# A change to a kernel

A Trainium2 kernel in raw Bass. Each change is traced through the code before it is run; then its result is given, and at the end why.

## The inputs

From the reference program:

~~~python
D_MODEL = 1024
BATCH = 1
SEQ = 512
DEPTH = 2
GRID_W = 64
CTX_LEN = 256
D_MIX = D_MODEL
BRANCH_W = D_MIX // 2
A_HEADS = 8
A_QK = BRANCH_W // (2 * A_HEADS)
A_V = 2 * A_QK
CONV_W = 3
C_HEADS = 8
C_HEAD_DIM = BRANCH_W // C_HEADS
NA_KH = 8
NA_KW = 16
D_GROUPS = 8
D_GROUP_W = BRANCH_W // D_GROUPS
Q_BLOCK = 128
ROPE_BASE = 10000.0
EPS = 1e-6
N_EVEN = (DEPTH + 1) // 2
N_ODD = DEPTH // 2
EVEN_IN = 8 * BRANCH_W
ODD_IN = 6 * BRANCH_W
N_MIXERS = 2
N_ATTN_LAYERS = (DEPTH + 1) // 2
N_SGU_LAYERS = DEPTH // 2
N_HEADS = 16
N_KV_HEADS = 4
HEAD_DIM = 64
Q_PER_KV = N_HEADS // N_KV_HEADS
WINDOW = 128
BLOCK = 128
Q_DIM = N_HEADS * HEAD_DIM
KV_DIM = N_KV_HEADS * HEAD_DIM
QKV_DIM = Q_DIM + 2 * KV_DIM
ALIBI_MAX_BIAS = 8.0
CHUNK = 128
SGU_HALF = 3 * D_MODEL
N_SGU_GROUPS = 8
SGU_GROUP_DIM = SGU_HALF // N_SGU_GROUPS
D_FF = 2816
CONV_WIDTH = 3
_drawn_inputs = setup_inputs
def setup_inputs(seed=0):
    out = dict(first_inputs(seed))
    for name, value in second_inputs(seed + 1).items():
        if name != "x":
            out[name + "_2"] = value
    return out
def setup_inputs(seed=0):
    import zlib
    import numpy as np
    out = dict(_drawn_inputs(seed))
    spreads = {}
    factors = {'lam_a': 8.0,
     'rpb_c': 6.061,
     'sgu_ln_g_2': 4.099,
     'sgu_ln_b_2': 8.0,
     'sgu_b_s_2': 2.931,
     'ffn_conv_b_2': 3.935}
    for name, (base, spread) in spreads.items():
        noise = np.random.default_rng([zlib.crc32(name.encode()), seed]).standard_normal(out[name].shape)
        drawn = base * np.exp(spread * noise) if base else spread * noise
        out[name] = __import__('jax').numpy.asarray(drawn.astype(out[name].dtype))
    for name, factor in factors.items():
        out[name] = (out[name] * factor).astype(out[name].dtype)
    return out
~~~

## The kernel

This version passes the check below. Parts that the changes do not touch are left out, as marked.

~~~python
import math
from contextlib import ExitStack
import numpy as np
import concourse.bass as bass
from concourse import mybir
from concourse.alu_op_type import AluOpType as ALU
ACT = mybir.ActivationFunctionType
AX = mybir.AxisListType.X
F32 = mybir.dt.float32
F32R = mybir.dt.float32r
ds = bass.ds
P = 128
# ... lines 13 to 15 left out
TA = TX + TC
# ... lines 17 to 30 left out
def _params():
    at = 0
    for name, n in (("b_mod", 48), ("pre", 16), ("post", 16), ("conv_b", 12), ("subln", 1),
                    ("mix_pre", 16), ("mix_post", 16), ("ffn_pre", 16), ("ffn_post", 16),
                    ("b_qkv", 10), ("b_o", 8), ("cw0", 2 * FT), ("cw1", 2 * FT), ("cw2", 2 * FT),
                    ("cb", 2 * FT), ("ln_g", ST), ("ln_b", ST), ("cond", 16), ("b_v", 256),
                    ("sinks", 16), ("lam", 128), ("pick", 2)):
        PARAMS[name] = (at, n)
        at += n
    return at
N_PARAMS = _params()
PHASES = [("even", 16, 2048),
          ("out0", 4, 2048), ("odd", 12, 2048), ("out1", 4, 2048), ("qkv", 6, 2048),
          ("wo", 4, 2048), ("ffn0_in", 22, 2048), ("ffn0_out", 16, 1408),
          ("sgu_v", 12, 2048), ("sgu_u", 12, 2048), ("sgu_out", 16, 1536),
# ... lines 46 to 52 stand in the diff
    WIDTH_OF += [_w] * _n
N_PANELS = len(WIDTH_OF)
def build_kernel(nc, dram, out):
    with ExitStack() as ctx:
        def sem(name):
            return ctx.enter_context(nc.semaphore(name))
        def sb(name, shape):
            return ctx.enter_context(nc.sbuf_tensor(name, shape, F32))
        work_at = (nc.sbuf_base + 31) // 32 * 32
        sb("work", [P, WORK])
        x = sb("x", [P, KT, TX])
        whi = sb("whi", [P, RING, 2048])
        ring_at = (nc.sbuf_base + 31) // 32 * 32
# ... lines 66 to 70 left out
        wave = sb("wave", [P, 2, 512])
# ... lines 72 to 91 left out
        mraw = nc.alloc_sbuf_tensor_at("mraw", [P, 2048], F32, offset=late_at)
# ... lines 93 to 95 left out
        ps = ctx.enter_context(nc.psum_tensor("ps", [P, 8, 512], F32))
        def place(name, at, shape, dtype=F32):
            return nc.alloc_sbuf_tensor_at(name, [P, *shape], dtype, offset=work_at + 4 * at)
        def parts(name, at, shape):
            return place(name, at, shape, F32R)
        def par(name, i, n=1):
            return pc[:, ds(PARAMS[name][0] + i, n)]
        h1hi, h1lo = parts("h1hi", 0, [KT, TA]), parts("h1lo", 6144, [KT, TA])
        cx = place("ctx", 12288, [KT, TC])
        A0 = 14336
        eq, ek = place("eq", A0, [4, TA]), place("ek", A0 + 3072, [4, TA])
        ev = place("ev", A0 + 6144, [6, 512])
        hwide, esq = place("hwide", A0 + 3072, [4, 6, P]), place("esq", A0, [4, TA])
        eql, ekl = parts("eql", A0, [4, TA]), parts("ekl", A0 + 3072, [4, TA])
        ega, eob, eot = (place(k, A0 + 9216 + i * 3072, [4, TA]) for i, k in enumerate(("ega", "eob", "eot")))
        zpad = place("zpad", A0 + 15360, [776])
        ycv = place("ycv", A0 + 16200, [776])
# ... lines 113 to 118 stand in the diff
        oprob = [place(f"oprob{i}", 8192 + i * 1536, [2, TA]) for i in range(3)]
        ept = [place(f"ept{i}", i * 768, [6, P]) for i in range(4)]
        prob = [place(f"prob{i}", 6144 + i * 1536, [2, TA]) for i in range(2)]
        prob.append(temp[:, 0:2 * TA].rearrange("p (m n) -> p m n", m=2))
        oq, ok = place("oq", A0, [4, TX]), place("ok", A0 + 2048, [4, TA])
        ov = place("ov", A0 + 5120, [6, 512])
        oql, okl = parts("oql", A0, [4, TX]), parts("okl", A0 + 2048, [4, TA])
        ogn, ogd, oud, oot = (place(k, A0 + 8192 + i * 2048, [4, TX]) for i, k in enumerate(("ogn", "ogd", "oud", "oot")))
        o1hi, o1lo = parts("o1hi", 0, [KT, TX]), parts("o1lo", 4096, [KT, TX])
        dft = place("dft", 12288, [1285])
        dft_cos, dft_sin = (dft[:, i * 514:i * 514 + 514].rearrange("p (t n) -> p t n", t=2) for i in range(2))
        dft_mid = dft[0:1, 1028:1285]
        fourx = place("fourx", 13600, [512])
        four = place("four", A0 + 16384, [2, 1024])
        fold = oot
        mirror = [place(f"mirror{i}", 2048 + i * 512, [512])[:, :] for i in range(3)]
        bias_t = [temp[:, 0:1920].rearrange("p (a r n) -> p a r n", a=2, r=15),
                  place("bias_t1", A0 + 16384, [2, 15, 64])[:, :, :, :]]
        h2hi, h2lo = parts("h2hi", 0, [KT, TX]), parts("h2lo", 4096, [KT, TX])
        gpost, final = place("gpost", 0, [D]), place("final", 1024, [4, D])
        xt_end = place("xt_end", 32256, [512])
        whole = [None, mraw[:, 0:D], mraw[:, D:2 * D], wave[:].rearrange("p a n -> p (a n)")]
        x_tok = [[xt_end[:, :], temp[:, 2048:2304], small[:, :]]] + [[whole[t][:, 0:512], whole[t][:, 512:D]] for t in range(1, 4)]
        y2, ywo = place("y2", 0, [KT, TX]), place("ywo", 8192, [KT, TX])
        mhi, mlo = parts("mhi", 8192, [ST, TX]), parts("mlo", 20480, [ST, TX])
        vtok = place("vtok", 20480, [ST, 4, P])
        sq8 = place("sq8", 8192, [8, TX])
        sk2, skd = place("sk2", 12288, [2, TX]), place("skd", 13312, [4, TX])
        sv = place("sv", 15360, [4, 256])
        alibi = place("alibi", 16384, [N_HEADS, 256])
        sprob = [place(f"sprob{i}", 20480 + i * 1024, [4, 256]) for i in range(4)]
        spt = [place(f"spt{i}", 29696 + i * 1024, [2, 512]) for i in range(2)]
        so, sqh = place("so", 25600, [8, TX]), parts("sqh", 25600, [8, TX])
        sql, skl = parts("sql", 8192, [8, TX]), parts("skl", 13312, [4, TX])
        svp = place("svp", 24576, [3, 256])
        ESTK, OSTK, SSTK = ([(FIRST[k] + 1 + i) % RING for i in range(2)] for k in ("out0", "out1", "wo"))
# ... lines 155 to 157 left out
        esb3 = parts("esb3", A0 + 15360 + 3 * TA, [TA])
# ... lines 159 to 167 left out
        tap = [place(f"tap{i}", 19456 + i * 512, [TX])[:, :] for i in range(2)]
        gel = place("gel", 31744, [TX])[:, :]
# ... lines 170 to 179 left out
        mod_rows, mod_cols = sem("mod_rows"), sem("mod_cols")
        wide_done = sem("wide_tile_done")
        cond_ready = sem("cond_ready")
        mod_ready = sem("mod_ready")
# ... lines 184 to 196 left out
        c_sq, c_acc, c_mm, c_rt = (sem(n) for n in ("ctx_squares", "ctx_added", "ctx_summed", "ctx_root"))
# ... lines 198 to 214 left out
        mod_in, mod1_in, mod_used, late_in = ([sem(f"mod_in{i}") for i in range(6)], sem("mod1_in"),
                                                sem("mod_used"), sem("late_in"))
        ea = {k: sem(f"even_{k}") for k in ("scores", "negmax", "exp", "probs", "transposed",
                                            "stack", "bank_shared", "copied", "pv", "out", "hi", "lo", "sq", "sums", "var", "root",
                                            "inverse", "spread", "normed", "mixed", "lam", "lam_exp")}
        oa = {k: sem(f"odd_{k}") for k in ("scores", "negmax", "exp", "transposed", "bank_shared",
                                           "copied", "copied_dve", "pv", "out", "hi", "lo", "bias_in", "bias",
                                           "inverse", "spread", "normed", "mixed_hi", "mixed_d", "mixed")}
        o_free = sem("odd_free")
        fo = {k: sem(f"fourier_{k}") for k in ("const", "folded", "half", "copied", "full", "out")}
        y_free = sem("out_panels_free")
        Y_AT = {"out0": 0, "out1": 4, "wo": 8, "ffn0_out": 12, "sgu_out": 20, "ffn1_out": 28}
        v_free = sem("v_copied")
        alibi_ready, dist_in = sem("alibi_ready"), sem("dist_in")
        sa = {k: sem(f"swa_{k}") for k in ("scores", "negmax", "exp", "transposed", "copied", "copied_dve", "pv", "out",
                                           "hi", "lo", "k_hi", "k_lo", "v_prev", "inverse", "spread", "scaled",
                                           "mixed_hi", "mixed")}
# ... lines 232 to 235 left out
        sg = {k: sem(f"sgu_{k}") for k in ("v", "moments", "root", "normed", "gelu", "gated",
                                           "rowsum", "ws", "rows_copied", "uhalf")}
        EVEN_UNITS = [(hp, t, a) for hp in range(4) for t in range(6) for a in range(2)]
        EVEN_MOVES = [2 if t < 4 else 1 for _, t, _ in EVEN_UNITS]
        moved = [sum(EVEN_MOVES[:u]) for u in range(len(EVEN_UNITS) + 1)]
        ROPE = [(side, j) for j in range(4) for side in range(2)]
        EV_BANK, OV_BANK = (0, 1, 4, 2, 3, 5), (0, 1, 2, 3, 4, 5)
        FOUR_BANK = (3, 4, 6, 7)
        LONG_BANK = {"ffn0_out": (2, 3, 0, 1), "sgu_out": (0, 1, 2, 3)}
        def head_sums_at(t):
            return ps[:, 2, 256:268] if t < 3 else ps[:, 6, 0:12]
        WITH_PREV = [sum(1 for v in range(u) if v % 4) for u in range(17)]
# ... lines 248 to 254 stand in the diff
        def _(sp):
            sp.dma_start(pc[:], dram["params"]).then_inc(params_in, 16)
            sp.dma_start(mats[:], dram["mats"]).then_inc(params_in, 16)
            for i in range(2):
                sp.dma_start(x[:, 4 * i:4 * i + 4, :], dram["xT"][:, 4 * i:4 * i + 4, :]).then_inc(x_in[i], 16)
            sp.dma_start(cx[:], dram["ctxT"]).then_inc(ctx_in, 16)
            def load(phase, k, n):
                if n >= RING:
                    sp.wait_ge(panel_done, n - RING + 1)
                sp.dma_start(raw[:, n % RING, 0:WIDTH_OF[n]], dram[phase][k, :, :])\
                    .then_inc(raw_loaded[n % RING], 16)
            def load_mod0(i):
                sp.dma_start(mod_w[i // 4][:, 2 * (i % 4):2 * (i % 4) + 2, :],
                             dram["mod0"][2 * i:2 * i + 2, :, :].rearrange("k p n -> p k n")).then_inc(mod_in[i], 16)
# ... lines 269 to 272 left out
            sp.wait_ge(mod_used, 8)
            for i in range(4, 6):
                load_mod0(i)
            sp.dma_start(wave[:], dram["wave"]).then_inc(consts_in, 16)
            sp.dma_start(small[:], dram["dft64"]).then_inc(consts_in, 16)
            sp.dma_start(mask64[:], dram["mask64"]).then_inc(consts_in, 16)
            for e in range(2, 16):
                load("even", e, e)
                if e in MOD1_AFTER:
                    m = MOD1_AFTER.index(e)
                    if m:
                        sp.wait_ge(mod_used, 12 + m)
                    sp.dma_start(mraw[:], dram["mod1"][m, :, :]).then_inc(mod1_in, 16)
            def build_stack(hp):
# ... lines 287 to 293 stand in the diff
                for a in range(2):
                    q, k_high, k_low = stack(hp % 2, a)
                    for m in range(2):
                        rows = slice(64 * a + 32 * m, 64 * a + 32 * m + 32)
                        for part in range(2):
                            to = slice(64 * m + 32 * part, 64 * m + 32 * part + 32)
                            sp.dma_start(q[to, :].bitcast(F32), (qhi, eql[:, hp, :])[part][rows, :].bitcast(F32)).then_inc(ea["stack"], 16)
                            sp.dma_start(k_high[to, :].bitcast(F32), khi[rows, :].bitcast(F32)).then_inc(ea["stack"], 16)
                            sp.dma_start(k_low[to, :].bitcast(F32), ekl[rows, hp, :].bitcast(F32)).then_inc(ea["stack"], 16)
            for phase, count, width in PHASES[1:]:
                p0 = FIRST[phase]
                for k in range(count):
                    n = p0 + k
                    if (phase, k) == ("out0", 1):
                        for hp in range(4):
                            build_stack(hp)
                        sp.wait_ge(ea["scores"], 36)
                    elif (phase, k) == ("out0", 2):
                        sp.wait_ge(ea["scores"], 48)
                    elif (phase, k) == ("out1", 1):
                        sp.wait_ge(oa["scores"], 8)
                    elif (phase, k) == ("out1", 2):
                        sp.wait_ge(oa["scores"], 16)
                    elif (phase, k) == ("wo", 1):
                        sp.wait_ge(sa["scores"], 16)
                    load(phase, k, n)
                    if (phase, k) == ("ffn1_out", 2):
                        sp.dma_start(gpost[:], dram["gpost"]).then_inc(late_in, 16)
# ... lines 322 to 327 stand in the diff
            sp.wait_ge(out_done, 16 * 4)
        @block.tensor
        def _(pe):
            def r(ap):
                return ap.bitcast(F32R)
            def mm3(o, lhi, llo, rhi, rlo, first, last, **kw):
                pe.matmul(o, r(lhi), r(rhi), start=first, stop=False, **kw)
                pe.matmul(o, r(lhi), r(rlo), start=False, stop=False, **kw)
                return pe.matmul(o, r(llo), r(rhi), start=False, stop=last, **kw)
            def w(n, hl, kt, width=256, at=0, cols=P):
                return (whi, wlo)[hl][:, n % RING, kt * width + at:kt * width + at + cols]
            def x_part(n, bank, j, kt, hi, lo, first, last):
                return mm3(ps[:, bank, :], w(n, 0, kt, at=j * P), w(n, 1, kt, at=j * P),
                           hi[:, kt, 0:TX], lo[:, kt, 0:TX], first, last)
            def ctx_part(n, bank, j, kt, hi, lo, first, last, **kw):
                return mm3(ps[:, bank, j * TC:(j + 1) * TC], w(n, 0, kt, at=j * P), w(n, 1, kt, at=j * P),
# ... lines 344 to 394 left out
            def third_panel(n, key):
                pe.wait_ge(split_done, n + 1)
                for j in range(2):
                    for kt in range(KT):
                        if (j, kt) == (1, 0):
                            pre_sums(key)
                        elif (j, kt) == (1, 5):
# ... lines 402 to 404 left out
            def token_part(n, bank, t, kt, hi, lo, first, last, **kw):
                o = ps[:, bank + t // 2, t % 2 * 256:t % 2 * 256 + 256]
                lhi, llo = r(hi[:, kt, t * P:(t + 1) * P]), r(lo[:, kt, t * P:(t + 1) * P])
                rhi, rlo = r(w(n, 0, kt, cols=256)), r(w(n, 1, kt, cols=256))
# ... lines 409 to 411 left out
            def token_panel(n, bank, tiles, hi, lo):
                pe.wait_ge(split_done, n + 1)
                for t in range(tiles):
                    for kt in range(KT):
                        last = token_part(n, bank, t, kt, hi, lo, kt == 0, kt == KT - 1)
                last.then_inc(panel_done, 1)
            def wide_part(n, bank, t, kt, hi, lo):
                o = ps[:, bank, :]
                lhi, llo = r(hi[:, kt, t * P:(t + 1) * P]), r(lo[:, kt, t * P:(t + 1) * P])
                rhi, rlo = r(w(n, 0, kt % 4, width=512, cols=512)), r(w(n, 1, kt % 4, width=512, cols=512))
# ... lines 422 to 424 left out
            def wide_tile(n, half, bank, t, hi, lo):
                for kt in range(4 * half, 4 * half + 4):
                    last = wide_part(n, bank, t, kt, hi, lo)
                return last
            def wide_second_half(n, banks, hi, lo):
                pe.wait_ge(split_done, n + 1)
                for t, bank in enumerate(banks):
                    last = wide_tile(n, 1, bank, t, hi, lo)
                    if t < len(banks) - 1:
                        last.then_inc(wide_done, 1)
                last.then_inc(panel_done, 1)
            def mod_panel(layer, k):
                if layer == 0:
# ... lines 438 to 445 stand in the diff
                    for g in range(4):
                        kt = 4 * half + g
                        last = pe.matmul(mod_bank(layer, k)[32 * g:32 * g + 32, :], cs[:, kt, :],
                                         panel[:, kt * 256:(kt + 1) * 256], start=half == 0, stop=half == 1)
                last.then_inc(mod_used, 1)
            def mod_columns(layer, k):
                pe.wait_ge(mod_rows, 12 * layer + k + 1)
# ... lines 453 to 459 stand in the diff
                for t in tiles:
                    done = pe.matmul(ps[:, 6, 48 + t:49 + t], tile[:, t * P:(t + 1) * P], ones[:, 0:1],
                                     start=first and t == tiles[0], stop=last, skip_group_check=True)
                return done
            def last_out_panel(n, banks, hi, lo, norm, kts=range(KT)):
                pe.wait_ge(split_done, n + 1)
                for j in range(2):
                    for i, kt in enumerate(kts):
                        if (j, i) == (1, 4):
                            acc_sums(norm)
                        last = x_part(n, banks[j], j, kt, hi, lo, i == 0, i == KT - 1)
                    if j == 0:
# ... lines 472 to 502 left out
            def ctx_spread(i):
                pe.wait_ge(c_rt, 2 * i + 2)
# ... lines 505 to 523 left out
            for g in range(4):
                mod_panel(0, 2 * g)
                if g == 2:
                    pe.wait_ge(mod_ready, 1)
                elif g == 3:
                    pe.wait_ge(mod_ready, 2)
                mod_panel(0, 2 * g + 1)
                mod_columns(0, 2 * g)
                if g == 0:
                    spread("pre0", range(6))
                mod_columns(0, 2 * g + 1)
# ... lines 535 to 542 left out
            def even_panel(e):
# ... lines 544 to 546 left out
                elif e >= 10:
                    pe.wait_ge((zed, b_free)[s], (e - 8) // 2)
                elif e in (2, 3):
# ... lines 550 to 557 left out
                elif e == 5:
# ... lines 559 to 563 left out
            for k in range(8, 12):
                mod_panel(0, k)
                mod_columns(0, k)
            for e in range(2, 16):
                if 4 <= e < 12:
                    side, j = ROPE[e - 4]
                    pe.wait_ge(e_free, 2 * side + j // 2 + 1)
                    if e > 4:
                        pe.wait_ge(rot_done, e - 4)
                    pe.matmul(ps[:, 7, :], rot, (eq, ek)[side][:, j, 0:TX], start=True, stop=True).then_inc(rot_mm, 1)
                even_panel(e)
                if e in MOD1_AFTER:
                    m = MOD1_AFTER.index(e)
                    if m == 0:
                        pe.wait_ge(mod_ready, 6)
# ... lines 579 to 586 stand in the diff
                return pe.matmul(o, q, r(wlo[:, slot, width + k_at:width + k_at + n]), start=False, stop=True)
            def even_scores(u):
                hp, t, a = EVEN_UNITS[u]
                b = 3 * (u % 2)
                if t == 0 and a == 0:
                    pe.wait_ge(ea["stack"], 384 * (hp + 1))
                if u >= 2:
                    pe.wait_ge(ea["exp"], 2 * (u - 1))
                if t == 0 and a == 0 and hp >= 2:
                    pe.wait_ge(ea["var"], hp - 1)
                def term(o, m, i, k0, n):
                    rows = slice(64 * m, 64 * m + 64)
                    q, *k = stack(hp % 2, a)
                    return pe.matmul(o, q[rows, t * P:t * P + P], k[i][rows, k0:k0 + n], start=i == 0, stop=i == 1)
# ... lines 601 to 616 left out
            def even_pv(p, half):
                hp, t, _ = EVEN_UNITS[2 * p]
                kts = (range(3 * half, 3 * half + 3), range(4 + half, 5 + half))[t >= 4]
                if half == 0:
# ... lines 621 to 623 left out
                    elif t == 0 and hp:
# ... lines 625 to 673 left out
            p0 = FIRST["out0"]
            kts0 = (4, 5, 6, 7, 0, 1, 2, 3)
            def out0_part(k, i):
# ... lines 677 to 679 left out
                pe.wait_ge(ea["mixed"], i + 1)
# ... lines 681 to 701 left out
            def out_projection(phase, norm, hi, lo, parts_made, kts=range(KT)):
                p0 = FIRST[phase]
                for k in range(4):
                    s = k % 2
                    if k >= 2:
                        pe.wait_ge(y_free, Y_AT[phase] + k - 1)
# ... lines 708 to 710 left out
                    elif k < 3:
# ... lines 712 to 714 left out
            pe.wait_ge(y_free, Y_AT["out0"] + 1)
# ... lines 716 to 718 left out
            pe.wait_ge(y_free, Y_AT["out0"] + 2)
            pe.wait_ge(n_sq, KT * NORM["post0"] + 4)
            pe.wait_ge(c_sq, CTX_SQ + 4)
            pe.wait_ge(split_done, p0 + 4)
            for j in range(2):
                for i, kt in enumerate(kts0):
                    last = x_part(p0 + 3, 2 + j, j, kt, h1hi, h1lo, i == 0, i == KT - 1)
            last.then_inc(out_half, 1)
            for i, kt in enumerate(kts0):
                ctx_part(p0 + 3, 5, 0, kt, h1hi, h1lo, i == 0, i == KT - 1)
            acc_sums("post0")
            last_sums("post0")
            for i, kt in enumerate(kts0):
# ... lines 732 to 742 stand in the diff
            feature_panel(p0 + 3, (0, 1), None, h1hi, h1lo)
            ctx_sums(1)
            pe.wait_ge(o_free, 2)
            feature_panel(p0 + 4, (2, 3), None, h1hi, h1lo, between=lambda: ctx_spread(1))
            pe.wait_ge(o_free, 3)
            feature_panel(p0 + 5, (4, 5), None, h1hi, h1lo)
            pe.wait_ge(o_free, 5)
            pe.wait_ge(c_ok, C_AT["pre1"] + KT)
            feature_panel(p0 + 6, (0, 1), 2, h1hi, h1lo)
            pe.wait_ge(o_free, 6)
            feature_panel(p0 + 7, (4, 5), 3, h1hi, h1lo)
            pe.wait_ge(split_done, p0 + 9)
# ... lines 755 to 793 left out
            def odd_scores(p):
# ... lines 795 to 800 left out
                def term(o, a, i, k0, n):
                    rows = slice(64 * a, 64 * a + 64)
                    q = (whi[rows, slot, at + t * P:at + t * P + P], oql[rows, hp, t * P:(t + 1) * P])[i == 2]
                    k = (wlo[rows, slot, at + k0:at + k0 + n], okl[rows, hp, k0:k0 + n])[i == 1]
# ... lines 805 to 819 left out
            def odd_transposes(p, group):
# ... lines 821 to 823 left out
                elif p:
# ... lines 825 to 874 left out
            for i, kt in enumerate(kts1):
# ... lines 876 to 878 left out
                pe.wait_ge(oa["mixed_d"] if i < 4 else oa["mixed"], i % 4 + 1)
# ... lines 880 to 886 left out
            pe.wait_ge(y_free, Y_AT["out1"] + 1)
            pe.wait_ge(n_sq, KT * NORM["post1"] + 2)
            last_out_panel(p0 + 3, (3, 4), o1hi, o1lo, "post1", kts1)
            pe.wait_ge(y_free, Y_AT["out1"] + 2)
# ... lines 891 to 901 left out
            def swa_scores(u):
# ... lines 903 to 910 left out
                for j in range(2):
                    for i in range(3):
                        for half in range(2):
                            rows = slice(64 * half, 64 * half + 64)
                            q = (sqh, sql)[i == 2][rows, 2 * g + j, n * P:(n + 1) * P]
                            k = skl[rows, g, keys] if i == 1 else r(whi[rows, SSTK[0], g * TX + keys.start:g * TX + keys.stop])
# ... lines 917 to 919 left out
            def swa_transposes(u):
                pe.wait_ge(sa["exp"], 4 * (u + 1))
                for kt in range(0 if u % 4 else 1, 2):
                    if kt == 0:
                        pe.wait_ge(sa["copied"], WITH_PREV[u])
                    elif u:
# ... lines 926 to 968 left out
            out_projection("wo", "mixpost0", h2hi, h2lo, sa["mixed"])
# ... lines 970 to 993 left out
            def final_out():
                p0 = FIRST["ffn1_out"]
                for p in range(FT // 2):
                    pe.wait_ge(split_done, p0 + p + 1)
                    pe.wait_ge(ff["gated"], FT + 2 * p + 2)
                    for t in range(4) if p else (1, 2, 0, 3):
                        if p == 0 and t < 3:
                            pe.wait_ge(ff["scaled"], 2 * FT - (0, 2, 1)[t])
                        elif p == 0:
# ... lines 1003 to 1012 left out
            def long_out(phase, norm, kts, gated, made=0):
                p0 = FIRST[phase]
                for i, (t, half) in enumerate(HALVES):
                    n = p0 + i
                    if half == 0 and t >= 4:
                        pe.wait_ge(y_free, Y_AT[phase] + t - 3)
# ... lines 1019 to 1033 left out
            for kt in range(KT):
                if kt % 4 == 0:
                    pe.wait_ge(split_done, p0 + kt // 4 + 1)
                for t in range(4):
                    if kt == 0 and t % 2 == 0:
                        pe.wait_ge(n_ok["mixpre1"], t // 2 + 1)
                    elif kt and t == 0:
# ... lines 1041 to 1092 left out
        def _(act):
# ... lines 1094 to 1101 left out
            def copy(o, in_, func=ACT.Identity, **kw):
                return act.activation(o, in_, func, **kw)
            def square(key, kt, src, **kw):
# ... lines 1105 to 1107 left out
                elif kt >= 2:
# ... lines 1109 to 1112 left out
            def ctx_square(i, kt, src):
                if kt >= 2:
                    act.wait_ge(c_acc, CTX_ADD + ADDS * i + max(1, kt - 2))
                elif i:
# ... lines 1117 to 1122 left out
            def ctx_root(i):
                act.wait_ge(c_mm, 2 * i + 1)
                tell(copy(root[:, 4:6], csums, ACT.Sqrt, bias=eps[:, 0:1], scale=1.0 / D), c_rt, 2 * i + 1)
# ... lines 1126 to 1135 left out
                for kt in range(KT):
                    for at in (slice(0, 256), slice(256, 512)) if kt == 0 else (slice(0, 512),):
                        act.wait_ge(n_post, POST[after] + (1 + at.start // 256 if kt == 0 else kt + 2))
                        copy(h2hi[:, kt, at], x[:, kt, at], scale=gain(kt)).then_inc(n_hi[key], 1)
                    square(key, kt, x[:, kt, :])
                    if kt in (3, 4):
                        cast_part(cast, kt - 3)
                norm_root(key)
            def root_copy(key, count):
                act.wait_ge(n_mm, 2 * NORM[key] + 2)
                tell(copy(rxs[:], rx), rx_copied, count)
            def mod_row(layer, k):
                n = 12 * layer + k
# ... lines 1149 to 1155 stand in the diff
                 pc[:, PARAMS["cond"][0]:PARAMS["cond"][0] + 16].rearrange("p (a k) -> p a k", a=2),
                 ACT.Silu).then_inc(cond_ready, 1)
            act.preload_act_table(ACT.Sqrt)
            for kt in range(KT):
                if kt % 4 == 0:
                    act.wait_ge(x_in[kt // 4], 16)
                square("pre0", kt, x[:, kt, :])
            act.wait_ge(ctx_in, 16)
            for kt in range(KT):
                if kt >= 2:
                    act.wait_ge(c_acc, max(1, kt - 2))
                copy(sq[kt % 2][:, TX:TA], cx[:, kt, :], ACT.Square).then_inc(c_sq, 1)
            norm_root("pre0", range(6))
            mod_row(0, 0)
            mod_row(0, 1)
            for kt in range(KT):
# ... lines 1172 to 1175 left out
                if kt < 6:
                    mod_row(0, kt + 2)
                elif kt == 6:
# ... lines 1179 to 1184 left out
            for e in range(8):
                s = e % 2
                if e == 4:
                    mod_row(1, MOD1_AFTER.index(e))
                    continue
                if e == 5:
                    for t in range(6):
# ... lines 1192 to 1198 left out
                        elif t < 5:
# ... lines 1200 to 1206 left out
                if e == 1:
                    for k in range(8, 12):
                        mod_row(0, k)
                if e in MOD1_AFTER:
                    mod_row(1, MOD1_AFTER.index(e))
# ... lines 1212 to 1216 left out
            for j in range(4):
# ... lines 1218 to 1221 left out
                if e in MOD1_AFTER:
                    mod_row(1, MOD1_AFTER.index(e))
# ... lines 1224 to 1233 left out
                if e + 1 in MOD1_AFTER:
                    mod_row(1, MOD1_AFTER.index(e + 1))
# ... lines 1236 to 1259 left out
            def even_out(hp, part):
                act.wait_ge(ea["pv"], 6 * hp + (4, 6)[part])
                cols = (slice(0, TX), slice(TX, TA))[part]
                tell(copy(eot[:, hp, cols], ps[:, 7, 0:(TX, TC)[part]]), ea["out"], 2 * hp + part + 1)
# ... lines 1264 to 1266 left out
            for u, (hp, t, a) in enumerate(EVEN_UNITS):
# ... lines 1268 to 1280 left out
                elif (t, a) == (5, 0):
# ... lines 1282 to 1288 left out
            def out_copy(phase, norm, dst, bias=None, banks=(0, 2, 0, 2)):
                act.preload_act_table(ACT.Sqrt)
                for k in range(4):
# ... lines 1292 to 1304 left out
                    last.then_inc(y_free, 1)
                norm_root(norm)
            for k in range(4):
                n, s = FIRST["out0"] + k, k % 2
                if k < 3:
                    act.wait_ge(panel_done, n + 1)
                else:
                    act.wait_ge(out_half, 1)
                for j in range(2):
                    square("post0", 2 * k + j, ps[:, 2 * s + j, :])
                if k == 3:
                    copy(y1[:, 6:8, 0:TX], ps[:, 2:4, :]).then_inc(y_free, 1)
                    norm_root("post0")
                    act.wait_ge(panel_done, n + 1)
                for j in range(2):
                    ctx_square(0, 2 * k + j, ps[:, 4 + s, j * TC:(j + 1) * TC])
                step(copy(y1c[:, 2 * k:2 * k + 2, :], ps[:, 4 + s, :].rearrange("p (j n) -> p j n", j=2)))
# ... lines 1322 to 1332 stand in the diff
                    act.wait_ge(panel_done, FIRST["odd"] + k + 1)
                if b == 4:
                    for t in range(3 * s, 3 * s + 3):
                        if t < 5:
                            act.wait_ge(wide_done, 6 + t)
                        else:
                            act.wait_ge(panel_done, FIRST["odd"] + 10)
                        last = copy(ov[:, t, :], ps[:, OV_BANK[t], :])
                        if t % 3 < 2:
                            step(last)
                else:
                    at = ((0, 2), (4, 0), (2, 4), (0, 4), None, (6, 0))[b][s]
                    dst = (oq, ogn, oud, ok, None, ogd)[b][:, 2 * s:2 * s + 2, :]
# ... lines 1346 to 1361 left out
            def load_bias(hp):
# ... lines 1363 to 1366 left out
                act.dma_start(bias_t[hp % 2], dram["rpb"][2 * hp:2 * hp + 2, :, :, :].rearrange("a p r n -> p a r n"))\
# ... lines 1368 to 1375 left out
            act.dma_start(dft[:], dram["dft512"]).then_inc(fo["const"], 16)
# ... lines 1377 to 1394 left out
            act.dma_start(small[:], dram["dist"]).then_inc(dist_in, 16)
# ... lines 1396 to 1524 left out
            def long_copy(phase, norm):
                p0 = FIRST[phase]
                act.preload_act_table(ACT.Sqrt)
                for t in range(KT):
                    act.wait_ge(panel_done, p0 + HALVES.index((t, 1)) + 1)
                    bank = LONG_BANK[phase][t % 4]
                    square(norm, t, ps[:, bank, :])
                    copy(y2[:, t, :], ps[:, bank, :]).then_inc(y_free, 1)
# ... lines 1533 to 1547 left out
            for b in range(2):
                act.wait_ge(sg["rowsum"], 1)
                copy(wave[:, b, :], ps[:, 2 + b, :]).then_inc(sg["rows_copied"], 1)
# ... lines 1551 to 1559 left out
        def _(dve):
# ... lines 1561 to 1598 left out
            def ctx_inverse(i):
                dve.wait_ge(c_rt, 2 * i + 1)
                tell(dve.reciprocal(root[:, 4:6], root[:, 4:6]), c_rt, 2 * i + 2)
# ... lines 1602 to 1640 left out
            def post_then_scaled(post, y, copied, mul, pre, gain, ahead):
# ... lines 1642 to 1652 left out
                dve.wait_ge(y_free, Y_AT[copied] + (KT if y is y2 else 4))
# ... lines 1654 to 1679 left out
            dve.memset(cs[:], 0.0).then_inc(cond_ready, 1)
            step(dve.tensor_scalar(subl[:], par("subln", 0), 1.0 - LAM0, None, ALU.mult))
            step(dve.tensor_scalar(bq8[:, 0:2], par("b_qkv", 8, 2), -0.125, None, ALU.mult))
            dve.wait_ge(cond_ready, 1)
            for kt in range(1, KT):
                add_square("pre0", kt)
            for kt in range(1, KT):
                dve.wait_ge(c_sq, kt + 1)
                a, b = (sq[0], sq[1]) if kt == 1 else (acc, sq[kt % 2])
                tell(dve.tensor_tensor(acc[:, TX:TA], a[:, TX:TA], b[:, TX:TA], ALU.add), c_acc, kt)
            dve.wait_ge(raw_loaded[0], 16)
            step(dve.tensor_copy(whi[:, 0, :].bitcast(F32R), raw[:, 0, :]))
            norm_inverse("pre0", 6)
            tell(dve.tensor_tensor(wlo[:, 0, :].bitcast(F32R), raw[:, 0, :], whi[:, 0, :], ALU.subtract), split_done, 1)
            def modulation(layer, a, b, count):
                cols = ps[:, 6, 64 * layer:64 * layer + 48].rearrange("p (k c) -> p k c", c=2)
                for c in range(2):
                    tell(dve.tensor_tensor(modc[layer][:, a:b, c], cols[:, a:b, c],
                                           par("b_mod", 24 * layer + a, b - a), ALU.add), mod_ready, count + c)
            def input_scale(layer):
                for c in range(2):
                    step(dve.scalar_tensor_tensor(out=amul[:, :, c], in0=modc[layer][:, 8:16, c], scalar=1.0,
                                                  in1=par("pre", 8 * layer, 8), op0=ALU.add, op1=ALU.mult))
            def output_scale(layer):
                for c in range(2):
                    step(dve.tensor_tensor(gmul[:, :, c], modc[layer][:, 16:24, c], par("post", 8 * layer, 8), ALU.mult))
            def paired(ap, g):
                return ap.rearrange("p (r k) -> p r k", r=2)[:, :, 2 * g:2 * g + 2]
            def modulation_pair(g):
                dve.wait_ge(mod_cols, 2 * g + 2)
                cols = ps[:, 3 if g % 2 == 0 else 6, 0:32].rearrange("p (r k c) -> p r k c", r=2, c=2)
                made = modc[0][:, 0:16, :].rearrange("p (r k) c -> p r k c", r=2)
                tell(dve.tensor_tensor(made[:, :, 2 * g:2 * g + 2, :], cols[:, :, 2 * g:2 * g + 2, :],
# ... lines 1713 to 1741 left out
            dve.wait_ge(mod_cols, 12)
            modulation(0, 16, 24, 5)
            output_scale(0)
            dve.wait_ge(consts_in, 48)
            def rope(n):
# ... lines 1747 to 1749 left out
                step(dve.tensor_tensor(tmp, ps[:, 7, :], wave[:, 1, :], ALU.mult))
                step(dve.tensor_tensor(src, src, wave[:, 0, :], ALU.mult))
# ... lines 1752 to 1763 left out
            for j in range(4):
# ... lines 1765 to 1767 left out
                if j == 3:
                    split_at(FIRST["out0"])
# ... lines 1770 to 1772 left out
                if j < 2:
                    rope(5 + 2 * j)
                if j < 3:
                    split_at(10 + 2 * j)
                cw = [par("conv_b", 4 * tap_i + j) for tap_i in range(3)]
                step(dve.tensor_scalar(ycv[:, 0:769], zpad[:, 1:770], cw[1], None, ALU.mult))
                for a in (0, 2):
                    step(dve.scalar_tensor_tensor(out=ycv[:, 0:769], in0=zpad[:, a:a + 769], scalar=cw[a],
                                                  in1=ycv[:, 0:769], op0=ALU.mult, op1=ALU.add))
                if j == 3:
                    lamp = par("lam", 0, 128).rearrange("p (a b n) -> p a b n", a=2, b=2)
                    step(dve.tensor_tensor(lam_t[:].rearrange("p (a n) -> p a n", a=2), lamp[:, :, 0, :], lamp[:, :, 1, :], ALU.mult))
                    tell(dve.tensor_reduce(lam4[:, 0:2], lam_t[:].rearrange("p (a n) -> p a n", a=2), AX, ALU.add), ea["lam"], 1)
# ... lines 1786 to 1793 stand in the diff
                step(dve.tensor_tensor(eob[:, j, TX:TA], sgb[:, TX:TA], ycv[:, 513:769], ALU.mult))
                tell(dve.tensor_tensor(eob[:, j, 0:TX], sgb[:, 0:TX], ycv[:, 0:512], ALU.mult), b_free, j + 1)
            dve.wait_ge(ea["lam_exp"], 1)
            step(dve.tensor_tensor(lam4[:, 2:3], lam4[:, 1:2], lam4[:, 0:1], ALU.subtract))
            step(dve.tensor_scalar(lam4[:, 3:4], lam4[:, 2:3], -LAM0, None, ALU.add))
            def even_max(u):
                b, o = 3 * (u % 2), 2 * (u % 4)
                dve.wait_ge(ea["scores"], u + 1)
                if EVEN_UNITS[u][1] < 4:
                    scr = ps[:, b:b + 3, :].rearrange("p b n -> p (b n)").rearrange("p (m n) -> p m n", m=2)
                else:
                    scr = ps[:, b:b + 2, 0:TC]
                dve.tensor_reduce(stat[:, o:o + 2], scr, AX, ALU.max, negate=True).then_inc(ea["negmax"], 1)
# ... lines 1807 to 1815 left out
            def convolved_parts(hp):
                split_tensor(h1hi, h1lo, np.s_[:, 4 + hp, :], eob[:, hp, :], ea["mixed"], hp + 1)
# ... lines 1818 to 1849 left out
            split_at(FIRST["out0"] + 1)
            for t in range(4):
# ... lines 1852 to 1857 left out
                split_tensor(h1hi, h1lo, np.s_[:, t, :], ega[:, t, :], ea["mixed"], t + 5)
            p0 = FIRST["out0"]
# ... lines 1860 to 1866 left out
            dve.wait_ge(y_free, Y_AT["out0"] + 4)
# ... lines 1868 to 1872 left out
            input_scale(1)
            norm_inverse("pre1")
            pre_norm("pre1", h1hi, h1lo, lambda kt, c: amul[:, kt, c:c + 1],
                     lambda kt, c: modc[1][:, kt, c:c + 1])
            p0 = FIRST["odd"]
            split_at(p0 + 2)
            ctx_inverse(0)
            dve.wait_ge(c_mm, 2)
            for kt in range(KT):
                step(dve.scalar_tensor_tensor(out=y1c[:, kt, :], in0=y1c[:, kt, :], scalar=gmul[:, kt, 1:2],
                                              in1=rc, op0=ALU.mult, op1=ALU.mult))
                tell(dve.tensor_tensor(cx[:, kt, :], cx[:, kt, :], y1c[:, kt, :], ALU.add), c_ok, C_AT["post0"] + kt + 1)
                if kt >= 2:
# ... lines 1886 to 1891 stand in the diff
            ctx_inverse(1)
            ctx_pre_norm(h1hi, h1lo, lambda kt: amul[:, kt, 1:2], lambda kt: modc[1][:, kt, 1:2])
            for k in range(6, 9):
                split_at(p0 + k)
            dve.wait_ge(o_free, 6)
            mirrored = oud[:, :, 511:256:-1]
            dve.tensor_tensor(fold[:, :, 1:256], oud[:, :, 1:256], mirrored, ALU.add).then_inc(fo["folded"], 1)
            dve.tensor_tensor(fold[:, :, 257:512], oud[:, :, 1:256], mirrored, ALU.subtract).then_inc(fo["folded"], 1)
            for i in range(2):
                dve.tensor_copy(fold[:, :, 256 * i:256 * i + 1], oud[:, :, 0:1]).then_inc(fo["folded"], 1)
            for k in range(9, 12):
                split_at(p0 + k)
            def odd_lo(hp):
# ... lines 1905 to 1948 left out
            def odd_low(hp):
                dve.wait_ge(oa["mixed_hi"], hp + 5)
                dve.tensor_tensor(o1lo[:, hp, :], oot[:, hp, :], o1hi[:, hp, :].bitcast(F32), ALU.subtract)\
                    .then_inc(oa["mixed"], 1)
            odd_max(0)
            odd_max(1)
            for p in range(16):
# ... lines 1956 to 1964 left out
                elif 10 <= p < 14:
# ... lines 1966 to 2040 left out
            def swa_low(g):
                for t in range(2 * g, 2 * g + 2):
                    dve.wait_ge(sa["mixed_hi"], t + 1)
                    dve.tensor_tensor(h2lo[:, t, :], so[:, t, :], h2hi[:, t, :].bitcast(F32), ALU.subtract)\
                        .then_inc(sa["mixed"], 1)
# ... lines 2046 to 2134 left out
            def mix(k):
                s = k % 2
                for j in range(2):
# ... lines 2138 to 2140 left out
                    step(dve.scalar_tensor_tensor(out=base, in0=wave[:, g // 4, g % 4 * P:g % 4 * P + P],
# ... lines 2142 to 2145 left out
                    mixed = ps[:, 4 + 2 * s + j, :].rearrange("p (c n) -> p c n", c=4)
                    step(dve.scalar_tensor_tensor(out=mixed, in0=mixed, scalar=par("ln_g", dt),
# ... lines 2148 to 2212 left out
def _constants():
# ... lines 2214 to 2227 left out
    wave = np.stack([np.cos(ang.astype(np.float64)), np.sin(ang.astype(np.float64))], 1).astype(f)
# ... lines 2229 to 2249 left out
    return dict(mats=mats, wave=wave, dft64=dft64.reshape(P, 256), dft512=dft512, mask64=mask64,
# ... lines 2251 to 2256 left out
def _panels(w, cols=256):
    k, n = w.shape
    return w.reshape(k // P, P, n // cols, cols).transpose(2, 1, 0, 3).reshape(n // cols, P, -1)
# ... lines 2260 to 2272 left out
def kernel(**inputs):
# ... lines 2274 to 2276 left out
    params = dict(
# ... lines 2278 to 2287 left out
        pick=np.tile(np.eye(32, 2, dtype=np.float32), (4, 1)))
# ... lines 2289 to 2300 left out
    arrays["mod0"], arrays["mod1"] = _panels(g["w_mod"][0])[MOD0_ORDER], _panels(g["w_mod"][1])
# ... lines 2302 to 2304 left out
    arrays["out0"], arrays["out1"] = _panels(g["w_out"][0]), _panels(g["w_out"][1])
# ... lines 2306 to 2321 left out
    dram = {k: nc.dram_tensor(f"in_{k}", v.shape, mybir.dt.from_np(v.dtype), kind="ExternalInput").ap()
            for k, v in arrays.items()}
    out = nc.dram_tensor("out", (P, 4, D), F32, kind="ExternalOutput").ap()
    build_kernel(nc, dram, out)
    result = run_bass_kernel_spmd(nc, [{f"in_{k}": v for k, v in arrays.items()}], core_ids=[0]).results[0]["out"]
    return result.transpose(1, 0, 2).reshape(1, TX, D)
~~~

## The check

Each version is built for the chip and then run in the instruction-level simulator with its race detector on. The run must end, and the outputs must be finite and agree with the reference within bounds. A version can fail by a data race, a semaphore race, a deadlock, NaN or inf, wrong values, a read of memory that it has not written, or a refusal by the build. The simulator fills memory that was never written with NaN and refuses most reads of bytes that still belong to an earlier tile.

## Change 1, to the kernel above

~~~diff
--- before.py
+++ after.py
@@ -46,7 +46,7 @@
           ("ffn1_in", 22, 2048), ("ffn1_out", 11, 2048)]
 HALVES = [(0, 0), (1, 0), (0, 1), (1, 1)] + [(t, half) for t in range(2, KT) for half in range(2)]
 MOD0_ORDER = [0, 4, 1, 5, 2, 6, 3, 7, 8, 9, 10, 11]
-MOD1_AFTER = [2, 3, 4, 5, 6, 7, 8, 9, 10, 11, 12, 13]
+MOD1_AFTER = [2, 3, 4, 5, 6, 7, 8, 9, 10, 11]
 FIRST, WIDTH_OF = {}, []
 for _name, _n, _w in PHASES:
     FIRST[_name] = len(WIDTH_OF)
@@ -113,6 +113,7 @@
         sgb = place("sgb", A0 + 17000, [TA])
         y1, y1c = place("y1", A0, [KT, TX]), place("y1c", A0 + 16384, [KT, TC])
         mod_w = [place("mod_w0", A0, [8, 2048]), place("mod_w1", A0 + 9216, [4, 2048])]
+        mod_w2 = place("mod_w2", A0 + 4096, [2, 2048])
         rows_t = place("rows", A0 + 17800, [512])
         rows = [rows_t[:, i * 256:(i + 1) * 256] for i in range(2)]
         oept = [place(f"oept{i}", i * 4096, [12, P]) for i in range(2)]
@@ -248,7 +249,11 @@
         SWA_TILES = [u + WITH_PREV[u] for u in range(17)]
         block = ctx.enter_context(nc.Block())
         pick = par("pick", 0, 2)
+        def mod_row_buffer(layer, k):
+            return wave[:, 0, 256 * (k % 2):256 * (k % 2) + 256] if layer and k >= 10 else rows[k % 2]
         def mod_bank(layer, k):
+            if layer and k >= 10:
+                return ps[:, (1, 5)[k - 10], 0:256]
             at = 256 * layer
             return ps[:, 6 if layer else 5 if k < 8 else 7, at:at + 256]
         @block.sync
@@ -287,7 +292,7 @@
                 sp.wait_ge(ea["lo"], 2 * (hp + 1))
                 if hp < 2:
                     sp.wait_ge(panel_done, 15 + hp)
-                    sp.wait_ge(mod_used, 24)
+                    sp.wait_ge(mod_used, 22)
                 else:
                     sp.wait_ge(ea["scores"], 12 * (hp - 1))
                 qhi, khi = staged(hp)
@@ -322,6 +327,9 @@
                     if (phase, k) == ("out0", 2):
                         sp.dma_start(wst[:], dram["wsT"]).then_inc(late_in, 16)
                         sp.dma_start(bsb[:], dram["bs"]).then_inc(late_in, 16)
+                        sp.wait_ge(ea["mixed"], 8)
+                        for k in range(2):
+                            sp.dma_start(mod_w2[:, k, :], dram["mod1"][10 + k, :, :]).then_inc(mod1_in, 16)
             for t in range(4):
                 sp.wait_ge(n_post, FINAL_POST + t + 1)
                 sp.dma_start(out[:, t, :], final[:, t, :]).then_inc(out_done, 16)
@@ -438,8 +446,8 @@
                     pe.wait_ge(mod_in[k // 2], 16)
                     panel = mod_w[k // 8][:, k % 8, :]
                 else:
-                    pe.wait_ge(mod1_in, 16 * (k + 1))
-                    panel = mraw[:, :]
+                    pe.wait_ge(mod1_in, 16 * (k + 1 if k < 10 else 12))
+                    panel = mraw[:, :] if k < 10 else mod_w2[:, k - 10, :]
                 if k + 12 * layer:
                     pe.wait_ge(mod_rows, 12 * layer + k)
                 for half in range(2):
@@ -453,7 +461,7 @@
                 bank = 3 if layer == 0 and k in (0, 1, 4, 5) else 6
                 for j in range(2):
                     at = 64 * layer + 4 * (k if layer else MOD0_ORDER[k]) + 2 * j
-                    last = pe.matmul(ps[:, bank, at:at + 2], rows[k % 2][:, j * P:(j + 1) * P], pick,
+                    last = pe.matmul(ps[:, bank, at:at + 2], mod_row_buffer(layer, k)[:, j * P:(j + 1) * P], pick,
                                      start=True, stop=True)
                 last.then_inc(mod_cols, 1)
             def column_sums(tile, tiles, first, last):
@@ -579,8 +587,8 @@
                     else:
                         mod_columns(1, m - 1)
                     mod_panel(1, m)
-                elif e == 14:
-                    mod_columns(1, 11)
+                elif e == 12:
+                    mod_columns(1, 9)
             def stacked_product(o, slot, q_at, width, k_at, n):
                 q = r(whi[:, slot, q_at:q_at + P])
                 pe.matmul(o, q, r(wlo[:, slot, k_at:k_at + n]), start=True, stop=False)
@@ -732,11 +740,17 @@
                 last = ctx_part(p0 + 3, 5, 1, kt, h1hi, h1lo, i == 0, i == KT - 1)
             last.then_inc(panel_done, 1)
             spread("post0", range(4))
+            pe.wait_ge(y_free, Y_AT["out0"] + 3)
+            mod_panel(1, 10)
             ctx_sums(0)
             sums_by_tile("pre1", range(4))
             spread("pre1", range(4))
+            mod_columns(1, 10)
+            pe.wait_ge(c_rt, 1)
+            mod_panel(1, 11)
             p0 = FIRST["odd"]
             paced_pair(p0, h1hi, h1lo, n_ok["pre1"])
+            mod_columns(1, 11)
             ctx_spread(0)
             feature_panel(p0 + 2, (4, 5), None, h1hi, h1lo)
             pe.wait_ge(o_free, 1)
@@ -1149,7 +1163,7 @@
                 act.wait_ge(mod_used, n + 1)
                 if n >= 2:
                     act.wait_ge(mod_cols, n - 1)
-                copy(rows[k % 2], mod_bank(layer, k)).then_inc(mod_rows, 1)
+                copy(mod_row_buffer(layer, k), mod_bank(layer, k)).then_inc(mod_rows, 1)
             act.wait_ge(params_in, 32)
             act.wait_ge(cond_ready, 1)
             copy(cs[:, :, 0:2].rearrange("p k a -> p a k"),
@@ -1322,11 +1336,13 @@
                 if k < 3:
                     copy(y1[:, 2 * k:2 * k + 2, 0:TX], ps[:, 2 * s:2 * s + 2, :]).then_inc(y_free, 1)
             ctx_root(0)
+            mod_row(1, 10)
             for kt in range(KT):
                 act.wait_ge(n_post, POST["post0"] + kt + 1)
                 square("pre1", kt, x[:, kt, :])
             norm_root("pre1")
             hi_parts("pre1", h1hi, 1)
+            mod_row(1, 11)
             def odd_out(k):
                 b, s = k // 2, k % 2
                 if b < 4 or b == 5:
@@ -1786,8 +1802,8 @@
                 if j == 2:
                     even_lo(0)
                 if j == 3:
-                    dve.wait_ge(mod_cols, 24)
-                    modulation(1, 0, 24, 7)
+                    dve.wait_ge(mod_cols, 22)
+                    modulation(1, 0, 20, 7)
                 dve.wait_ge(sg_in, j + 1)
                 step(dve.tensor_tensor(sgb[:, TX:TA], sgb[:, TX:TA], ps[:, 5, 0:TC], ALU.mult))
                 tell(dve.tensor_tensor(sgb[:, 0:TX], sgb[:, 0:TX], ps[:, 2, :], ALU.mult), b_read, j + 1)
@@ -1886,6 +1902,8 @@
                     add_ctx_square(1, kt - 1)
                 if kt == 4:
                     split_at(p0 + 3)
+            dve.wait_ge(mod_cols, 24)
+            modulation(1, 20, 24, 9)
             output_scale(1)
             split_at(p0 + 4)
             split_at(p0 + 5)
~~~

### Trace

1. The diff, hunk by hunk.
- MOD1_AFTER shrinks from 12 to 10 entries (e = 2..11).
- `mod_w2` is new at A0+4096, 2×2048 words.
- `mod_row_buffer` sends rows 10 and 11 to `wave[:, 0, ...]`. `mod_bank` sends them to banks 1 and 5.
- `build_stack` waits for mod_used 22 in place of 24.
- SP waits for ea["mixed"] 8, then loads two mod1 panels (mod1_in).
- `mod_panel` and `mod_columns` pick the new operands. The last even column call moves to e == 12.
- PE gets `mod_panel`/`mod_columns` for 10 and 11 around spread pre1 and `paced_pair`.
- ACT gets `mod_row(1, 10)` and `mod_row(1, 11)`.
- DVE splits `modulation` into 0..20 (mod_cols 22, mod_ready 7 and 8) and 20..24 (mod_cols 24, mod_ready 9 and 10).

2. Even phase counts. At e=11, m=9: `mod_columns(1, 8)`, then `mod_panel(1, 9)`, bringing mod_used to 12+10=22. At e=12, `mod_columns(1, 9)` brings mod_cols to 22. DVE waits for 22 and reads columns for chunks 0..19, which are k=0..9 at two chunks each. The ACT guards test `e in MOD1_AFTER` and `e + 1 in MOD1_AFTER`, so rows 10 and 11 drop out there. mraw has its last reader at mod_used 22, matching `build_stack`. Counts agree.

3. New loads. The inner `for k in range(2)` reuses k, but it is the last statement in the printed body, and the outer iterator resets k. mod1_in receives 10+2 increments of 16, or 192. Both late panels wait for 192, the full sum. Earlier waits stop at 160, and the late DMAs are issued only after mixed 8, so they cannot satisfy those.

4. Can SP hang on ea["mixed"] 8? Only out0 panel 3 and later loads are held back. Mixed 5..8 come from `split_tensor(... t + 5)`, after `split_at(FIRST["out0"] + 1)`, whose panel is already loaded. The printed order shows no need for panel 3 before that. No cycle appears.

5. Bytes of `mod_w2`: words A0+4096..A0+8192. y1 ends at A0+4096; ega begins at A0+9216; y1c begins at A0+16384. ek, ev and hwide overlap it, but belong to attention, which mixed 8 ends. In the odd phase ok (A0+2048..5120) and ov (A0+5120..8192) overlap. ACT writes them after panel_done of odd panels 6 and later, issued on PE after `mod_panel(1, 11)`. The Trainium skill's TensorE page says matmuls complete in program order. Closed.

6. Row storage. rows is at A0+17800..18312, inside y1c (A0+16384..18432), so it would be live data by now. The change uses wave columns 0..255 and 256..511 instead. The printed rope reads of wave are finished, and the next printed writer of it comes in the sgu phase. Where cs lives is left out.

7. Bank 1 for row 10. Its old content is out0 panel 2 (s=0, banks 0 and 1). ACT copies it to y1[:, 4:6] and raises y_free to Y_AT+3, which PE now awaits. ACT then reads bank 1 after mod_used 23. The next writer is `paced_pair`, after `mod_columns(1, 10)` waited for mod_rows 23. Closed on both sides.

8. Bank 5 for row 11. Context panel 3 sits there. ACT finishes its squares and the y1c copy before `ctx_root(0)` gives c_rt 1, and PE waits for that. The next writer, `feature_panel(p0 + 2, (4, 5))`, follows `mod_columns(1, 11)`, which waits for mod_rows 24. Closed.

9. Is there a cycle? `mod_panel(1, 10)` needs mod_rows 22 (row 9) and the loads. ACT's `ctx_root(0)` needs c_mm 1, issued right after that panel. `mod_row(1, 10)` follows, then the pre1 squares that PE's sums need. c_rt 1 comes from ACT before them. ACT reaches `mod_row(1, 11)` after hi_parts, which need DVE rather than the paced pair. DVE's mod_cols 24 is issued before `ctx_spread(0)`, and DVE already needs c_mm 2. Everything advances.

10. Column writes go to bank 6: at = 64+40 = 104..107 for k=10, and 108..111 for k=11. Could `mod_columns(1, 10)` meet a reader of the sums? ACT's csums read precedes mod_rows 23, and spread pre1 follows the inverse, which follows ACT's read of the pre1 sums. `mod_columns(1, 11)` comes after c_rt 1 and before `ctx_spread(0)`. These writes are ordered against the printed readers.

11. Now the new DVE read: `modulation(1, 20, 24, 9)` reads `ps[:, 6, 64:112]` columns 104..111, twice, after the y1c loop. What does PE do to bank 6 then? The printed `column_sums` writes `ps[:, 6, 48 + t:49 + t]`. Context tiles are t=4 and 5, matching `root[:, 4:6]` in `ctx_root`, so `ctx_sums(1)` plausibly writes 6:52..53; its body is left out.

12. Which waits order `ctx_sums(1)` against that read? On PE it follows `feature_panel(p0 + 3)`, whose split was made at kt == 4, inside the DVE loop. The sums need c_acc and c_sq. The loop's adds run kt-1 = 1..6, the sixth at kt=7, and no seventh add stands among the printed lines before `ctx_inverse(1)`. ACT's last square needs only c_ok for kt=7, also given before the modulation. So everything the sums visibly depend on is ready before DVE executes the new read. No PE wait on mod_ready 9 or 10 was added, and split p0+4, which would order later PE panels, comes after `ctx_sums(1)`.

13. Does disjointness of columns 52..53 and 104..111 close it? The Trainium skill's PSUM page says a TensorE write and a VectorE access to the same bank and quadrant collide even at disjoint columns. The kernel itself guards this elsewhere: `pe.wait_ge(mod_ready, 6)` precedes the first layer 1 panel in bank 6, and mod_ready 1 and 2 protect alternating banks 3 and 6. Formerly all of layer 1's modulation was read in the even phase, far from these sums.

14. A backlog on PE in panels p0+2 and p0+3 could let DVE read first in one timing, but that is no semaphore edge. The other direction is not ordered either: DVE waits only for mod_cols 24, given long before.

15. Values look sound: chunks 20..23 are in modc before `output_scale(1)`, and counts 9 and 10 follow 7 and 8. The likeliest failure is the unordered bank 6 pair, PE's second context sums against DVE's late modulation read. The left-out `ctx_sums` body leaves some doubt. The forecast is a PSUM bank conflict reported as a data race.

Verdict before the run: it fails with a data race (chance of passing: 35 in 100).

### Result

The version failed with a data race.

~~~text
PsumBankConflict: PSUM bank conflict (core 0): PE WRITE(ps) and the earlier DVE READ(ps) both use PSUM bank 6, partitions 0-31, and nothing orders them: the earlier instruction is DVE instruction #487 and engine PE is only synchronized with DVE instructions through #485.
Prior Instruction I-15650 : DVE TensorTensor wait:S[mod_ready]>=9 out=[dt.float32@modc1_set+41:[[48, 128], [2, 4]]] in=[dt.float32@ps_set+3177:[[4096, 128], [2, 4]], dt.float32@pc_set+44:[[817, 128], [1, 4]]] op=AluOpType.add  update:S[mod_ready]++1
Current Instruction I-4269 :  PE Matmult wait:S[ctx_added]>=19 out=[dt.float32@ps_set+3124:[[4096, 128], [1, 1]]] in=[dt.float32@mats_set+128:[[512, 128], [1, 1]], dt.float32@temp_set+2048:[[2304, 128], [1, 128]]] start_tensor_calc=True stop_tensor_calc=False tile_size=(128, 128) tile_position=(0, 0) 
~~~

## Trying a fix

Steps 11 to 14 found this: PE's offset 3124 is bank 6, column 52, in `ctx_sums(1)`; DVE #487's 3177 starts at column 105 in `modulation(1, 20, 24, 9)`. ctx_added 19 covers DVE only through #485. PE needs mod_ready 10 before those sums.

~~~diff
--- before.py
+++ after.py
@@ -756,4 +756,5 @@
             pe.wait_ge(o_free, 1)
             feature_panel(p0 + 3, (0, 1), None, h1hi, h1lo)
+            pe.wait_ge(mod_ready, 10)
             ctx_sums(1)
             pe.wait_ge(o_free, 2)
~~~

Counts 9 and 10 belong to the two late reads, so 10 covers both before PE writes bank 6 again. Their mod_cols 24 comes earlier on PE, and the sums already need the DVE loop's last add, so no new cycle appears. The remaining risk is a fault hidden behind this one, such as another user of `wave` or `mod_w2` bytes in left-out lines. Chance of passing: 84 in 100.

The patched version passed the check.

The run confirms that waiting for mod_ready 10 orders the pair and that the check finds nothing further; the patched version was not run on a chip. It cures the fault and gives up only the overlap of the late modulation with the context sums. Naming `ctx_sums(1)` guesses at a left-out body, though ctx_added 19 fits. Reading the late columns right after `dve.wait_ge(c_mm, 2)` looks like another place; it was not tried.

## Why change 1 failed

The rule that decides the case is stated by the message and by the Trainium skill's PSUM page: two engines in one bank and quadrant need an order even at disjoint columns. By that page, an overlap on a chip raises `PSUM_COLLISION` and can corrupt the read modulation. How often the two overlap there was not measured.

In the original kernel `modulation(1, 0, 24, 7)` ran in the even phase, before DVE raised the later `ea["mixed"]` counts that PE awaits in `out0_part`.

The trace in hindsight. The trace's forecast was right, by the real cause. Steps 11 to 13 decided it. Step 12's count of six adds agrees with 19 = 7+6+6, whose middle six stand in left-out lines; this supports its reading of the PE write, which also rested on left-out lines.

Step 11 is false in "columns 104..111, twice": `cols[:, a:b, c]` makes each add read four columns, 104, 106, 108, 110 and then 105, 107, 109, 111.

Step 5 is false in "ACT writes them after panel_done of odd panels 6 and later" as far as `ov` goes: tiles 0 to 4 wait for `wide_done, 6 + t`, and only tile 5 waits for panel_done.

Step 12 is false in "needs only c_ok for kt=7": `ctx_square` also has `act.wait_ge(c_acc, CTX_ADD + ADDS * i + max(1, kt - 2))`, which at kt=7 asks for the fifth of the loop's adds. That add also comes before the modulation, so the step's conclusion stands.

The result all but settles the doubt over the hidden sums body. Steps 4 and 9 also leaned on unprinted lines. In the patched version the new wait adds no cycle, as step 9's order of mod_cols 24 before `ctx_spread(0)` suggests.

To carry over. When a PSUM access is moved on one engine, list every access another engine makes to that bank and quadrant around the new place, disjoint columns included. For each, find waits that order the two one way or the other: the other access after the moved one, or the moved one after it.
